# A change to a kernel

A Trainium2 kernel in Tile for eight cores. Each change is traced through the code before it is run; then its result is given, and at the end why.

## The inputs

From the reference program:

~~~python
D_MODEL = 1024
BATCH = 1
SEQ = 2048
DEPTH = 1
MIX_WIDTH = D_MODEL
ATT_WIDTH = MIX_WIDTH // 2
RWKV_WIDTH = MIX_WIDTH - ATT_WIDTH
HD_ATT = 64
H_ATT = ATT_WIDTH // HD_ATT
HD_RWKV = 64
H_RWKV = RWKV_WIDTH // HD_RWKV
Q_LORA = 256
KV_LATENT = 128
IDX_HEADS = 8
IDX_DIM = 64
TOPK_MAX = 256
Q_BLOCK = 128
NUM_BUCKETS = 32
MAX_DISTANCE = 128
DECAY_LORA = 64
AAA_LORA = 64
GATE_LORA = 160
GN_EPS = 64e-5
ATT_COLS = Q_LORA + KV_LATENT + IDX_DIM + IDX_HEADS
RWKV_COLS = 3 * RWKV_WIDTH + DECAY_LORA + AAA_LORA + GATE_LORA
IN_COLS = ATT_COLS + RWKV_COLS
D_FF = -(-8 * D_MODEL // 768) * 256
NORM_EPS = 1e-6
kernel_name = "hybrid_dsa_rwkv7_sandwich_adaln"
~~~

The reference program's inputs, by name, type and shape, before any split over the cores:

~~~text
x: bfloat16 [1, 2048, 1024]
c: bfloat16 [1, 1024]
rel_bias: bfloat16 [32, 8]
ada_w: bfloat16 [1, 1024, 6144]
ada_b: bfloat16 [1, 6144]
mix_pre_norm: bfloat16 [1, 1024]
mix_post_norm: bfloat16 [1, 1024]
ffn_pre_norm: bfloat16 [1, 1024]
ffn_post_norm: bfloat16 [1, 1024]
w_in: bfloat16 [1, 1024, 2280]
q_norm: bfloat16 [1, 256]
w_uq: bfloat16 [1, 256, 8, 64]
w_idx_q: bfloat16 [1, 256, 8, 64]
kv_norm: bfloat16 [1, 128]
idx_k_norm: bfloat16 [1, 64]
w_uk: bfloat16 [1, 8, 128, 64]
w_uv: bfloat16 [1, 8, 128, 64]
mu_shift: bfloat16 [1, 1824]
w0: bfloat16 [1, 512]
w_decay_up: bfloat16 [1, 64, 512]
a0: bfloat16 [1, 512]
w_aaa_up: bfloat16 [1, 64, 512]
w_gate_up: bfloat16 [1, 160, 512]
k_k: bfloat16 [1, 512]
k_a: bfloat16 [1, 512]
r_k: bfloat16 [1, 8, 64]
ln_x_gain: bfloat16 [1, 512]
ln_x_bias: bfloat16 [1, 512]
w_out: bfloat16 [1, 1024, 1024]
w_ffn_gate: bfloat16 [1, 1024, 2816]
w_ffn_up: bfloat16 [1, 1024, 2816]
w_ffn_down: bfloat16 [1, 2816, 1024]
~~~

## The kernel

This version passes the check below. Parts that the changes do not touch are left out, as marked.

~~~python
import contextlib
import ml_dtypes
import numpy as np
import concourse.bass as bass
import concourse.tile as tile
from concourse import mybir
from concourse.libnrt import PhysicalAddress, get_dma_mask_from_physical, logical_to_physical_core_id
from concourse.kernels.custom_comms.mesh import tile_mesh_allgather_device, tile_mesh_alltoall_device
F32 = mybir.dt.float32
BF = mybir.dt.bfloat16
FH = mybir.dt.float16
FR = mybir.dt.float32r
AF = mybir.ActivationFunctionType
OP = mybir.AluOpType
AX = mybir.AxisListType
GROUPS = [list(range(8))]
ALL8 = ("core_a", "core_b", "hbm")
NBIS = 13
DFF = 2816
NFT = DFF // 128
def input_shard_spec():
    return {"ada_w": (None, None, ALL8), "ada_b": (None, ALL8)}
def _t5_bucket(rel):
    nf = np.maximum(rel, 1).astype(np.float32)
    large = 16 + (np.log(nf / np.float32(16)) / np.float32(np.log(8.0)) * np.float32(16)).astype(np.int32)
    return np.where(rel < 16, rel, np.minimum(large, 31))
def _consts():
# ... lines 28 to 38 left out
    D = np.zeros((128, 8, 128))
# ... lines 40 to 43 left out
    E = np.zeros((128, 16))
    E[p, p % 16] = 1
    cols["E"] = E
    F = np.zeros((128, 8))
# ... lines 48 to 63 left out
class Arena:
    def __init__(self, pool, base, size):
        self.pool, self.cur, self.end, self.tags = pool, base, base + size, {}
    def __call__(self, shape, dt, name, tag=None, bufs=1, size=0):
        tag = tag or name
        if tag not in self.tags:
            n = mybir.dt.size(dt)
            for d in shape[1:]:
                n *= d
            n = max(size, (n + 31) // 32 * 32)
            self.tags[tag] = self.cur, bufs
            self.cur += n * bufs
            assert self.cur <= self.end, (name, self.cur, self.end)
        off, bufs = self.tags[tag]
        return self.pool.tile(shape, dt, name=name, tag=tag, bufs=bufs, offset=off)
def kernel(tc, ins, outs):
    with contextlib.ExitStack() as es:
        _kernel(tc, ins, outs, es)
def _kernel(tc, ins, outs, es):
    nc = tc.nc
    pid = nc.sync.partition_id()
    V, S, G, PE = nc.vector, nc.scalar, nc.gpsimd, nc.tensor
    dma = nc.sync.dma_start
    def mm(out, lhsT, rhs, start, stop):
        PE.matmul(out, lhsT, rhs, start=start, stop=stop, skip_group_check=True)
# ... lines 89 to 108 left out
    KB = 1024
# ... lines 110 to 134 left out
    PSB = {"ps": (0, 4), "wide": (0, 2), "acc": (8192, 1), "tp": (10240, 1), "r": (12288, 2), "acc2": (12288, 1), "tp2": (14336, 1)}
    def ps(tag="ps", dt=F32):
        off, bufs = PSB[tag]
        n = (512 if dt == F32 else 1024) * (2 if tag == "wide" else 1)
        return pp.tile([128, n], dt, name="ps_" + tag, tag=tag, bufs=bufs, offset=off)
# ... lines 140 to 196 left out
    def K(name):
        a, n = coff[name]
        return kb[:, a:a + n]
# ... lines 200 to 210 left out
    def rsqrt(out, in_):
        n = 1
        for d in in_.shape[1:]:
            n *= d
        G.tensor_tensor(out, in_, nhalf[:in_.shape[0], :n], op=OP.pow)
    def C(name, i=0, n=1):
        part, o = pos[name]
        return cv[:, 128 * part + o + i:128 * part + o + i + n]
    def row_stat(src, npart, ncol, inv_n, eps, out, tag):
        junk = cp([128, 1024], BF, "junk", bufs=1)
        S.activation(junk[:npart, :ncol], src, AF.Square, accum_out=out)
        V.tensor_scalar(out, out, inv_n, eps, op0=OP.mult, op1=OP.add)
        rsqrt(out, out)
    def rst(tag="rs", bufs=4):
        return cp([128, 1], F32, tag, bufs=bufs)
    def norm_x(xt, tag):
        rs = rst(tag, 1)
        row_stat(xt, 128, 1024, 1.0 / 1024, 1e-6, rs[:], tag)
        xn = qsB([128, 1024], F32, "xn" + tag)
        V.tensor_scalar(xn[:], xt, rs[:], None, op0=OP.mult)
        return xn
# ... lines 232 to 279 left out
    def load_cv(part):
        pst2 = ps("tp", BF)
        PE.transpose(pst2[:, :128], vrow[part][:], identb)
        V.tensor_copy(cv[:, 128 * part:128 * part + 128], pst2[:, :128])
        if part == 0:
            V.tensor_copy(cvb[:], pst2[:, :16])
# ... lines 286 to 473 left out
    def bcast_rows(col, nm):
        o = cp([128, 1024], BF, nm)
        for q in range(2):
            p = ps()
            for k in range(4):
                dg = cp([128, 128], FH, "dg", bufs=2)
                V.tensor_scalar(dg[:], identb, col[:, 4 * q + k:4 * q + k + 1], None, op0=OP.mult)
                mm(p[:, 128 * k:128 * k + 128], K("ones"), dg[:], True, True)
            S.copy(o[:, 512 * q:512 * q + 512], p[:])
        return o
    gmv = bcast_rows(g_m, "gmv")
    gfv = bcast_rows(g_f, "gfv")
    def proj(i, m):
        p = ps("r")
        for kt in range(8):
            mm(p[:m, 0:257], wrk[:, kt, 128 * i:128 * i + m], hc_hi[:, kt, :], kt == 0, kt == 7)
        return p
    omu = cp([128, 15], F32, "omu")
    V.tensor_scalar(omu[:], C("mu_shift", 0, 15), -1.0, 1.0, op0=OP.mult, op1=OP.add)
    def shifted(i, m, out):
        p = proj(i, m)
        s1 = ew([128, 257], F32, "s1", bufs=1)
        S.activation(s1[:m], p[:m, 0:257], AF.Copy, scale=C("mu_shift", i)[:m])
        V.scalar_tensor_tensor(out, p[:m, 1:257], omu[:m, i:i + 1], s1[:m, 0:256], op0=OP.mult, op1=OP.add)
# ... lines 498 to 512 left out
    GC = cp([128, 4, 4], F32, "GC")
# ... lines 514 to 519 left out
    CD = -0.5 * float(np.exp(-0.5))
# ... lines 521 to 525 left out
    L = rkB(A4, F32, "L")
# ... lines 527 to 561 left out
    G.tensor_tensor(f2(lp), f2(L), f2(ld), op=OP.subtract)
# ... lines 563 to 585 left out
    G.tensor_tensor(c4(Bh), c4(Btl), gcb, op=OP.mult)
    G.tensor_tensor(c4(Kh), c4(Kt), gcb, op=OP.mult)
    for a in range(4):
        V.tensor_scalar(rkk[:, a, :], r_[:, a, :], C("r_k", a), None, op0=OP.mult)
    G.tensor_tensor(f2(rkk), f2(rkk), f2(k2), op=OP.mult)
# ... lines 591 to 608 left out
    PQ = rkP([64, 4, 8, 128], BF, "PQ")
    DG = cr([128, 2, 8, 64], BF, "DG")
# ... lines 611 to 620 left out
    def v4(p):
        return p[:].rearrange("p (a n) -> p a n", a=4)
    P4 = [128, 4, 128]
    grp = {}
    def chunk_group(cpi, par):
# ... lines 626 to 630 left out
        def four(f):
            p = ps(ptag)
            for a in range(4):
                f(p[:, 128 * a:128 * a + 128], a)
            return p
        def masked(lh, rh, mask, dst):
            p = four(lambda o, a: mm(o, sl(lh, a), sl(rh, a), True, True))
            V.tensor_tensor(dst[:], v4(p), K(mask).unsqueeze(1).to_broadcast(P4), op=OP.mult)
            return dst
        gi = 2 * cpi + par
        NT = masked(Btl, At, "mup", cr(P4, BF, "NT0", bufs=2))
        N = cr(P4, BF, "N0", bufs=2)
# ... lines 643 to 647 left out
        X = crx(P4, BF, f"X{cpi}", bufs=4)
# ... lines 649 to 654 left out
        for k in range(6):
# ... lines 656 to 661 left out
            X = Xn
            if k < 5:
# ... lines 664 to 666 left out
                if k < 4:
# ... lines 668 to 670 left out
                    N = Nn
                NT = NTn
# ... lines 673 to 689 left out
        FT = rkC([64, 4, 128], BF, f"FT{gi}")
# ... lines 691 to 696 left out
    def chunk_pair(cpi):
        gens = [chunk_group(cpi, par) for par in range(2)]
        while gens:
            for g in list(gens):
                if next(g, 1):
                    gens.remove(g)
# ... lines 703 to 722 left out
    def keyaps(base, k0, n):
        r = []
        k = k0
        while k < k0 + n:
            if k % 256 == 0 and k0 + n - k >= 256:
                m = (k0 + n - k) // 256
                r.append((k - k0, 256 * m, kvg[:, k // 256:k // 256 + m, base:base + 256]))
                k += 256 * m
            else:
                r.append((k - k0, 128, kvg[:, k // 256, base + k % 256:base + k % 256 + 128]))
                k += 128
        return r
# ... lines 735 to 737 left out
    def idx_scores(t):
# ... lines 739 to 757 left out
        B = Bs[:, t:t + 1]
# ... lines 759 to 763 left out
    def bisect(t):
        ZE, ZS = 1e-26, 2.0 ** -88
# ... lines 766 to 770 left out
        B = Bs[:, t:t + 1]
        stp = cp([128, 32], F32, f"stp{t}")
        def junk():
            return scA([128, 2048], BF, "cjunk1", tag="cjunk") if t else bj0([128, 1024], BF, "cjunk0")
        def count():
            jk = junk()
            if t:
                jka = scA([128, 2048], BF, "cjunk2", tag="sc2")
                S.activation(jka[:, :na], score[t][:, nd:], AF.Sign, bias=tt_[:], scale=-1.0, accum_out=sgn[:])
            V.tensor_scalar(jk[:, :nd], score[t][:, :nd], tt_[:], 0.0, op0=OP.is_ge, op1=OP.add, accum_out=cnt[:])
            if t:
                V.scalar_tensor_tensor(cnt[:], cnt[:], 2.0, sgn[:], op0=OP.mult, op1=OP.subtract)
# ... lines 783 to 839 left out
    XB = cs([64, 8, 128], BF, "XB", bufs=2)
    G.memset(XB[:, :, 64:128], 0.0)
    G.tensor_copy(XB[:, :, 0:64], ident32[0:64, 0:64].unsqueeze(1).to_broadcast([64, 8, 64]))
    for c in range(4):
# ... lines 844 to 851 left out
        XB = XBn
# ... lines 853 to 881 left out
        for h in range(8):
            a, par = h // 2, h % 2
            X, RbT, RkT, FT = grp[cpi, par]
            mm(p[:, 64 * h:64 * h + 64], RkT[:, a, :], tokV[:, cpi, a, 64 * par:64 * par + 64], True, False)
            mm(p[:, 64 * h:64 * h + 64], RbT[:, a, :], X[:, a, 64:128], False, False)
            for e in range(2):
                mm(p[64 * e:64 * e + 64, 64 * h:64 * h + 64], FT[:, a, 64 * e:64 * e + 64], Sc[:, 2 * cpi + e, 64 * h:64 * h + 64], False, e == 1)
        pys.append(p)
    for cpi in range(2):
        p = pys[cpi]
        p8 = p[:].rearrange("p (h i) -> p h i", h=8)
        mean = cp([128, 8], F32, "gmean", bufs=2)
        V.tensor_reduce(mean[:], p8, axis=AX.X, op=OP.add, negate=True)
        V.tensor_scalar(mean[:], mean[:], 1.0 / 64, None, op0=OP.mult)
        yc = cs([128, 8, 64], F32, "yc", tag="stg")
        V.tensor_tensor(yc[:], p8, mean[:].unsqueeze(2).to_broadcast([128, 8, 64]), op=OP.add)
        sq = cs([128, 8, 64], F32, "sq", tag="Sall")
        S.activation(sq[:], yc[:], AF.Square)
        va = cp([128, 8], F32, "gva", bufs=2)
        V.tensor_reduce(va[:], sq[:], axis=AX.X, op=OP.add)
        V.tensor_scalar(va[:], va[:], 1.0 / 64, 64e-5, op0=OP.mult, op1=OP.add)
        rsqrt(va[:], va[:])
        yn = cs([128, 8, 64], FH, "yn", tag="XB")
        V.tensor_tensor(yn[:], yc[:], va[:].unsqueeze(2).to_broadcast([128, 8, 64]), op=OP.mult)
        pt = ps("r", FH)
        for a in range(4):
            PE.transpose(pt[:, 128 * a:128 * a + 128], yn[:, 2 * a:2 * a + 2, :].rearrange("p h i -> p (h i)"), ident16[:])
        y = cs([128, 4, 128], FH, "y", tag="st_my")
        for a in range(4):
            S.activation(y[:, a, :], pt[:, 128 * a:128 * a + 128], AF.Identity, bias=C("ln_x_bias", a), scale=C("ln_x_gain", a))
        V.tensor_tensor(y[:], y[:], bv[:, :, 128 * cpi:128 * cpi + 128], op=OP.add)
        V.tensor_tensor(yr_my[:, :, :, 16 * cpi:16 * cpi + 16].rearrange("p s a m -> p a m s"), y[:].rearrange("p a (m s) -> p a m s", s=8), gT[:, :, 128 * cpi:128 * cpi + 128].rearrange("p a (m s) -> p a m s", s=8), op=OP.mult)
    yrT = cp([128, 8, 4, 32], BF, "yrT")
    tile_mesh_alltoall_device(tc, yrT[:].rearrange("p s a m -> p s (a m)"), yr_my[:].rearrange("p s a m -> p s (a m)"), replica_groups=GROUPS)
    yrc = attw([128, 4, 256], BF, "yrc")
    G.tensor_copy(yrc[:].rearrange("p a (s m) -> p a s m", s=8), yrT[:].rearrange("p s a m -> p a s m"))
    oT = attw([128, 8, 256], FH, "oT")
    yT = attw([128, 4, 256], BF, "yT")
    osbs = []
    def attention(t, j):
        nb = 8 * t + j + 1
        n = 128 * nb
        nu = t + 1
        nms = cp([128, 2], F32, "nms", bufs=3)
        sms = cp([128, 2], F32, "sms", bufs=3)
        sfx = ""
        ops = ps("acc" + sfx)
        for un in range(nu):
            k0 = 1024 * un
            nk = min(1024, n - k0)
            p = ps("wide")
            for c0 in range(0, nk, 512):
                w = min(512, nk - c0)
                for o, ww, ap in keyaps(0, k0 + c0, w):
                    mm(p[:, c0 + o:c0 + o + ww], qaT[:, t, j, :], ap, o == 0, False)
                b0 = max(n - 256, k0 + c0, 0)
                b1 = k0 + c0 + w
                if b1 > b0:
                    mm(p[:, b0 - k0:b1 - k0], ident16[:], Bt[:, b0 - (n - 256):b1 - (n - 256)], False, False)
                mm(p[:, c0:c0 + w], K("R")[:, 128 * j:128 * j + 128], maskn[t][:, k0 + c0:k0 + c0 + w], False, True)
            V.tensor_reduce(nms[:, un:un + 1], p[:, 0:nk], axis=AX.X, op=OP.max, negate=True)
            pr = wk2([128, 1024], FH, "pr", bufs=3)
            S.activation(pr[:, 0:nk], p[:, 0:nk], AF.Exp, bias=nms[:, un:un + 1], accum_out=sms[:, un:un + 1])
            pt = ps("tp" + sfx, FH)
            for b in range(nk // 128):
                PE.transpose(pt[:, 128 * b:128 * b + 128], pr[:, 128 * b:128 * b + 128], ident16[:])
            pT = wk2([128, 1024], FH, "pT", bufs=3)
            if (2 * j + un) % 3:
                V.tensor_copy(pT[:, 0:nk], pt[:, 0:nk])
            else:
                S.copy(pT[:, 0:nk], pt[:, 0:nk])
            for b in range(nk // 128):
                kb_ = k0 // 128 + b
                mm(ops[:, 128 * un:128 * un + 128], pT[:, 128 * b:128 * b + 128], kvg[:, kb_ // 2, 256 + 128 * (kb_ % 2):384 + 128 * (kb_ % 2)], un == 0 and b == 0, b == nk // 128 - 1)
        osb = cp([128, 128], FH, "osb", bufs=6)
        osbs.append(osb)
        wn = cp([128, 2], F32, "wn", bufs=3)
        if nu == 1:
            V.reciprocal(wn[:, 0:1], sms[:, 0:1])
            V.tensor_scalar(osb[:], ops[:, 0:128], wn[:, 0:1], None, op0=OP.mult)
        else:
            nm = cp([128, 1], F32, "nm", bufs=3)
            V.tensor_reduce(nm[:], nms[:], axis=AX.X, op=OP.min)
            S.activation(wn[:], nms[:], AF.Exp, bias=nm[:], scale=-1.0)
            V.tensor_tensor(sms[:], sms[:], wn[:], op=OP.mult)
            V.tensor_reduce(nm[:], sms[:], axis=AX.X, op=OP.add)
            V.reciprocal(nm[:], nm[:])
            V.tensor_scalar(wn[:], wn[:], nm[:], None, op0=OP.mult)
            o0 = cp([128, 128], F32, "o0", bufs=2)
            S.activation(o0[:], ops[:, 0:128], AF.Copy, scale=wn[:, 0:1])
            V.scalar_tensor_tensor(osb[:], ops[:, 128:256], wn[:, 1:2], o0[:], op0=OP.mult, op1=OP.add)
        if j % 4 == 3:
            pt = ps("tp" + sfx, FH)
            for q in range(4):
                PE.transpose(pt[:, 128 * q:128 * q + 128], osbs[q][:], ident16[:])
            S.activation(oT[:, :, 128 * t + 16 * j - 48:128 * t + 16 * j + 16].rearrange("p h (q i) -> p h q i", q=4), pt[:, 0:512].rearrange("p (q h i) -> p h q i", q=4, h=8), AF.Copy, scale=C("kv_norm"))
            del osbs[:]
    def out_heads(t):
        for a in range(4):
            p = ps()
            for e in range(2):
                mm(p[64 * e:64 * e + 64, 0:128], wuv[:, 2 * a + e, :], oT[:, 2 * a + e, 128 * t:128 * t + 128], True, True)
            S.copy(yT[:, a, 128 * t:128 * t + 128], p[:, 0:128])
    for j in range(8):
        attention(0, j)
    out_heads(0)
    x1 = fwA([128, 2, 1024], F32, "x1")
    hfT = fwA([128, 8, 256], FH, "hfT")
    wo = ins["w_out"][0].rearrange("(k p) c -> p k c", p=128)
    wots = []
    for k in range(0, 8, 2):
        wot = fwX([128, 2, 1024], BF, "wot", bufs=4)
        dma(out=wot[:], in_=wo[:, k:k + 2, :])
        wots.append(wot)
    def post(pq, resid, gv, out):
        ss = cp([128, 2], F32, "ss2", bufs=2)
        junk = cp([128, 1024], BF, "junk", bufs=1)
        for q in range(2):
            S.activation(junk[:, 0:512], pq[q][:], AF.Square, accum_out=ss[:, q:q + 1])
        tmps = [fwA([128, 512], F32, "tmp", bufs=2) for q in range(2)]
        for q in range(2):
            V.tensor_tensor(tmps[q][:], pq[q][:], gv[:, 512 * q:512 * q + 512], op=OP.mult)
        V.tensor_tensor(ss[:, 0:1], ss[:, 0:1], ss[:, 1:2], op=OP.add)
        V.tensor_scalar(ss[:, 0:1], ss[:, 0:1], 1.0 / 1024, 1e-6, op0=OP.mult, op1=OP.add)
        r = rst("rsp", 2)
        rsqrt(r[:], ss[:, 0:1])
        for q in range(2):
            V.scalar_tensor_tensor(out[:, 512 * q:512 * q + 512], tmps[q][:], r[:], resid[:, 512 * q:512 * q + 512], op0=OP.mult, op1=OP.add)
    def mix_out(t):
        ptag = "ps" if t else "r"
        pmx = [ps(ptag), ps(ptag)]
        for k in range(8):
            l = yT[:, k, 128 * t:128 * t + 128] if k < 4 else yrc[:, k - 4, 128 * t:128 * t + 128]
            for q in range(2):
                mm(pmx[q][:], l, wots[k // 2][:, k % 2, 512 * q:512 * q + 512], k == 0, k == 7)
        post(pmx, xi[:, t, :], gmv, x1[:, t, :])
        rs = rst("rsx", 2)
        row_stat(x1[:, t, :], 128, 1024, 1.0 / 1024, 1e-6, rs[:], "rsx")
        xn = fwA([128, 1024], FH, "x1n")
        V.tensor_scalar(xn[:], x1[:, t, :], rs[:], None, op0=OP.mult)
        p = ps(ptag, FH)
        for k in range(8):
            PE.transpose(p[:, 128 * k:128 * k + 128], xn[:, 128 * k:128 * k + 128], ident16[:])
        for k in range(8):
            if k % 2:
                V.tensor_scalar(hfT[:, k, 128 * t:128 * t + 128], p[:, 128 * k:128 * k + 128], s_f[:, k:k + 1], modv[:, 24 + k:25 + k], op0=OP.mult, op1=OP.add)
            else:
                S.activation(hfT[:, k, 128 * t:128 * t + 128], p[:, 128 * k:128 * k + 128], AF.Identity, scale=s_f[:, k:k + 1], bias=modv[:, 24 + k:25 + k])
    mix_out(0)
    wgv = ins["w_ffn_gate"][0].rearrange("(k p) c -> p k c", p=128)
    wuv_ = ins["w_ffn_up"][0].rearrange("(k p) c -> p k c", p=128)
    wdv = ins["w_ffn_down"][0].rearrange("(k p) c -> p k c", p=128)
    actT = fwD([128, NFT, 256], FH, "actT")
    wts = []
    def after_yr(T):
        G.tensor_copy(T, yrT[0:1, 7, 0, 0:8])
    for f in range(0, NFT, 2):
        wg2 = fwW([128, 8, 256], BF, "wg2", tag="ws", bufs=10)
        if f < 10:
            after_yr(wg2[0:1, 0, 0:8])
        dma(out=wg2[:], in_=wgv[:, :, 128 * f:128 * f + 256])
        wu2 = fwW([128, 8, 256], BF, "wu2", tag="ws", bufs=10)
        if f < 10:
            after_yr(wu2[0:1, 0, 0:8])
        dma(out=wu2[:], in_=wuv_[:, :, 128 * f:128 * f + 256])
        wd2 = fwD([128, 2, 1024], BF, "wd2", tag="wd2", bufs=11)
        after_yr(wd2[0:1, 0, 0:8])
        G.dma_start(out=wd2[:], in_=wdv[:, f:f + 2, :])
        wts.append((wg2, wu2, wd2))
    def gate_up(f, c0, nc_, ptag="ps"):
        wg2, wu2, wd2 = wts[f // 2]
        e = f % 2
        p = ps(ptag)
        for kt in range(8):
            mm(p[:, 0:nc_], wg2[:, kt, 128 * e:128 * e + 128], hfT[:, kt, c0:c0 + nc_], kt == 0, kt == 7)
        for kt in range(8):
            mm(p[:, 256:256 + nc_], wu2[:, kt, 128 * e:128 * e + 128], hfT[:, kt, c0:c0 + nc_], False, kt == 7)
        sl_ = fwA([128, 256], F32, "sl_", bufs=3)
        S.activation(sl_[:, :nc_], p[:, 0:nc_], AF.Tanh, scale=0.5)
        V.scalar_tensor_tensor(sl_[:, :nc_], sl_[:, :nc_], 1.0, p[:, 0:nc_], op0=OP.add, op1=OP.mult)
        V.scalar_tensor_tensor(actT[:, f, c0:c0 + nc_], sl_[:, :nc_], 0.5, p[:, 256:256 + nc_], op0=OP.mult, op1=OP.mult)
    def down(f, t, pf):
        for q in range(2):
            mm(pf[q][:], actT[:, f, 128 * t:128 * t + 128], wts[f // 2][2][:, f % 2, 512 * q:512 * q + 512], f == 0, f == NFT - 1)
    attention(1, 0)
    attention(1, 1)
    attention(1, 2)
    attention(1, 3)
    attention(1, 4)
    attention(1, 5)
    attention(1, 6)
    attention(1, 7)
    NF0 = 10
    NFL = NFT - 10
    for f in range(NF0):
        gate_up(f, 0, 128, "r")
    out_heads(1)
    mix_out(1)
    pf0 = [ps("acc"), ps("tp")]
    for f in range(NF0):
        gate_up(f, 128, 128)
        down(f, 0, pf0)
    for f in range(NF0, NFL):
        gate_up(f, 0, 256)
        down(f, 0, pf0)
    for f in range(NFL, NFT):
        gate_up(f, 0, 128)
        down(f, 0, pf0)
    og = [[fwO([128, 8, 512], BF, "og00"), fwO([128, 8, 512], BF, "og01")], [fwO([128, 8, 512], BF, "og10"), fwP([128, 8, 512], BF, "og11")]]
    for q in range(2):
        G.memset(og[1][q][:], 0.0)
    ob0 = fwA([128, 1024], BF, "ob0", tag="x1n")
    post(pf0, x1[:, 0, :], gfv, ob0[:])
    for f in range(NFL, NFT):
        gate_up(f, 128, 128)
    pf1 = [ps("r"), ps("r")]
    for q in range(2):
        for f in range(NFT):
            mm(pf1[q][:], actT[:, f, 128:256], wts[f // 2][2][:, f % 2, 512 * q:512 * q + 512], f == 0, f == NFT - 1)
    ov = outs[0].rearrange("o (t q r) d -> q t (o r) d", t=2, r=8)
    def broadcast(t, ob):
        with tc.collective(replica_groups=GROUPS, shared_outs=[og[t][0][:], og[t][1][:]], sems=2) as cc:
            for q in range(2):
                cc.remote_dma_broadcast_einops(og[t][q][:], ob[:, 512 * q:512 * q + 512], remote_sem=cc.sems[q], repeat="R p f -> S p R f")
            for q in range(2):
                cc.wait_inc(cc.sems[q], 16, acquire=[og[t][q][:]])
    def send_to_root(t, ob):
        with tc.collective(replica_groups=GROUPS, shared_outs=[og[t][0][:], og[t][1][:]], sems=2) as cc:
            for arm in tc.SwitchCoreId([mybir.EngineType.Pool], n=256):
                rank = arm.logical % 8
                phys = [logical_to_physical_core_id(arm.logical - rank + r, arm.node_id_4, trn_type="TRN2") for r in range(8)]
                masks = [get_dma_mask_from_physical(p, phys[0]) for p in phys]
                root = PhysicalAddress.from_phys(phys[0], node_id=arm.node_id_4)
                for q in range(2):
                    cc.remote_dma(og[t][q][:, rank, :], ob[:, 512 * q:512 * q + 512], remote_sem=cc.sems[q], pid=root.pnc, routing_id=root.rid, dma_engine_mask=masks[rank])
                if rank == 0:
                    for q in range(2):
                        cc.wait_inc(cc.sems[q], sum(bin(m).count("1") for m in masks), acquire=[og[t][q][:]])
    broadcast(0, ob0)
    for q in range(2):
        dma(out=ov[:, 0, :, 512 * q:512 * q + 512], in_=og[0][q][:])
    ob1 = fwA([128, 1024], BF, "ob1", tag="x1n")
    post(pf1, x1[:, 1, :], gfv, ob1[:])
    send_to_root(1, ob1)
    for q in range(2):
        dma(out=ov[:, 1, :, 512 * q:512 * q + 512], in_=og[1][q][:])
~~~

## The check

Each version is built for the chip and then run in the instruction-level simulator with its race detector on. The run must end, and the outputs must be finite and agree with the reference within bounds. A version can fail by a data race, a semaphore race, a deadlock, NaN or inf, wrong values, a read of memory that it has not written, or a refusal by the build. The simulator fills memory that was never written with NaN and refuses most reads of bytes that still belong to an earlier tile. Tile gives a tile its slot at its first write; tiles of one tag take their slots in the order in which the code first writes them, while other ready work may be reordered; a deadlock over slots is found when the kernel is built.

## Change 1, to the kernel above

~~~diff
--- before.py
+++ after.py
@@ -1079,8 +1079,9 @@
     mix_out(1)
     pf0 = [ps("acc"), ps("tp")]
     for f in range(NF0):
+        down(f, 0, pf0)
+    for f in range(NF0):
         gate_up(f, 128, 128)
-        down(f, 0, pf0)
     for f in range(NF0, NFL):
         gate_up(f, 0, 256)
         down(f, 0, pf0)
@@ -1088,8 +1089,6 @@
         gate_up(f, 0, 128)
         down(f, 0, pf0)
     og = [[fwO([128, 8, 512], BF, "og00"), fwO([128, 8, 512], BF, "og01")], [fwO([128, 8, 512], BF, "og10"), fwP([128, 8, 512], BF, "og11")]]
-    for q in range(2):
-        G.memset(og[1][q][:], 0.0)
     ob0 = fwA([128, 1024], BF, "ob0", tag="x1n")
     post(pf0, x1[:, 0, :], gfv, ob0[:])
     for f in range(NFL, NFT):
~~~

### Trace

1. Hunk by hunk.
 - Hunk 1, in the block after `mix_out(1)`: `down(f, 0, pf0)` for f in `range(NF0)` now has its own loop ahead of the loop of `gate_up(f, 128, 128)`. It touches PSUM tags "acc" and "tp" (`pf0`), tag "ps", `actT`, `hfT`, `wg2`, `wu2` and `wd2`.
 - Hunk 2: the two `G.memset(og[1][q][:], 0.0)` are removed. It touches the four `og` tiles, of which `og10` is in `fwO` and `og11` in `fwP`, each [128, 8, 512] BF.

2. Hunk 1, does `down` read `actT` before it is written? `down(f, 0, pf0)` reads `actT[:, f, 0:128]`. Those columns come from `for f in range(NF0): gate_up(f, 0, 128, "r")`, which stands before `out_heads(1)`. For f = 0, 5 and 9 the write of columns 0:128 is traced before the read. Columns 128:256, written by the moved-later `gate_up(f, 128, 128)`, are not read by `down` at t = 0. Closed by that earlier loop.

3. Hunk 1, accumulation. NFT = 2816 // 128 = 22, NF0 = 10, NFL = 12. The `down` calls run f = 0..9, then 10..11, then 12..21. `start` is true at f = 0 only and `stop` at f = 21 only, so the order of summation into `pf0` is unchanged. "acc" is at byte 8192 (bank 4) and "tp" at 10240 (bank 5); "ps" takes banks 0..3. No `start` of a `gate_up` falls in bank 4 or 5, so the `has_written` bits of `pf0` survive. This agrees with the Trainium skill's page on PSUM: a starting matmul clears only the bank that it writes.

4. Hunk 1, slots. Does `pf0` taking "acc" and "tp" earlier create a cycle? The last earlier users are `ops` and `pt` of `attention(1, 7)`, read into `osb` and `oT`, and `out_heads(1)` uses only "ps". None of these waits on a `down`. The first writes of "acc" and "tp" are still at f = 0, after attention, and "ps" keeps its order since `down` allocates nothing. The weights `wts[0..4]` needed by `gate_up(f, 128, 128)` hold "ws" slots; a later `ws` tile waits for that reader, and the tiles' writers are all issued earlier in code. With 22 "ws" tiles in 10 slots, tiles 10 and 11 (f = 10) reuse the slots of f = 0 once `gate_up(0, 128, 128)` finishes. That call needs `hfT`, not weights of f = 10. `wd2` has 11 slots for 11 tiles, so `down` waits on no slot recycled within that tag. No cycle is visible.

5. Hunk 1, coverage of `actT[:, f, 128:256]`: f = 0..9 from the new second loop, 10..11 from `gate_up(f, 0, 256)`, 12..21 from the loop after `post(pf0, ...)`. All 22 precede the `pf1` matmuls. Closed.

6. Hunk 2, who writes `og[1][q]` now? The only remaining writer is `send_to_root(1, ob1)`. For arm with rank r, `cc.remote_dma(og[t][q][:, rank, :], ..., pid=root.pnc, routing_id=root.rid, ...)` targets the root, `phys[0]`. On core 0, ranks 0..7 fill slices 0..7 of both tiles, and `cc.wait_inc` waits for the sum over all masks. The root's [128, 8, 512] is complete.

7. On cores 1..7, no transfer names them as destination, and the `wait_inc` stands under `if rank == 0`. Nothing on these cores writes a byte of `og[1][0]` or `og[1][1]`. Is the later read also limited to the root? The final loop is `dma(out=ov[:, 1, :, 512 * q:512 * q + 512], in_=og[1][q][:])`, outside any rank test, so every core executes it. On core 3, for instance, it reads 8 × 512 × 2 = 8192 bytes per partition from each tile, with zero of them written.

8. Does `shared_outs=[og[t][0][:], og[t][1][:]]` close it? It declares the tiles to the collective and can satisfy the build's tracking of a writer, but it moves no data on cores 1..7. The bytes under `og10` and `og11` therefore hold either an earlier tile of the arena, whose read is refused, or the NaN fill. The arena bases of `fwO` and `fwP` are left out, so which of the two applies is open; both are reads of memory this tile never wrote.

9. Contrast with t = 0: `broadcast(0, ob0)` uses `remote_dma_broadcast_einops` with pattern "R p f -> S p R f", and every core waits 16 on each semaphore. `og[0]` had no memset and needs none. The removed memset was the only local fill for the root-only exchange.

10. Weighing: hunk 1 is sound, closed by the earlier `gate_up(f, 0, 128, "r")` loop and the unchanged f order. Hunk 2 leaves seven cores copying unwritten `og[1]` tiles to the output on every schedule. The forecast is a read of unwritten or stale memory at the last output DMAs; a NaN in those cores' outputs is the lesser alternative.

Verdict before the run: it reads memory that it has not written, or goes out of bounds (chance of passing: 7 in 100).

### Result

The version read memory that it had not written, or went out of bounds.

~~~text
concourse.bass_interp.WorkerFailure: Worker process crashed during simulation: 2 (exit code 1), 3 (exit code 1), 4 (exit code 1), 5 (exit code 1), 6 (exit code 1)
Worker 2 raised RuntimeError: Attempt to read data for sbuf tensor og10_4516 (id: 647) accessed memory that's potentially conflicting with
- maskn1_1616 (line 78, id: 248)
- yrc_2807 (line 78, id: 426)
- oT_2809 (line 78, 
~~~

## Trying a fix

Steps 7 and 8 found it. Worker 2's refused tensor, `og10_4516` (id 647), is `og[1][0]`; its bytes still belong to `maskn1_1616` (id 248), `yrc_2807` (id 426) and `oT_2809`, where the message is cut. The removed fill must return for both q.

~~~diff
--- before.py
+++ after.py
@@ -1090,4 +1090,6 @@
         down(f, 0, pf0)
     og = [[fwO([128, 8, 512], BF, "og00"), fwO([128, 8, 512], BF, "og01")], [fwO([128, 8, 512], BF, "og10"), fwP([128, 8, 512], BF, "og11")]]
+    for q in range(2):
+        G.memset(og[1][q][:], 0.0)
     ob0 = fwA([128, 1024], BF, "ob0", tag="x1n")
     post(pf0, x1[:, 0, :], gfv, ob0[:])
~~~

Each core again writes all 8 x 512 elements per partition of `og10` and `og11`, so the seven non-root cores store zeros and the root's slices land after the fill. The order of the fill and the exchange is that of the passing kernel. The moved `down` loop stays; it allocates nothing and keeps f = 0..21. A fault hidden behind the first one is the only risk left, and a small one. Chance of passing: 95 in 100.

The patched version passed the check.

The run confirms that filling both tiles ends the refused read with the `down` loop moved ahead; the patched version was not run on a chip. It cures the fault and adds no order beyond that of the first kernel. It gives up hunk 2 whole. The patched version is the first kernel with hunk 1 alone, so its pass bears out hunk 1 in the simulator; the order that the forecast gives the root's slices was not tested apart.

## Why change 1 failed

The rule comes from the check's description: the simulator refuses most reads of bytes that still belong to an earlier tile. Before the change, the memset wrote every byte on every core. It supplies zeros, not results: the rows of t = 1 on cores 1 to 7 are zero in the passing kernel too, so their values evidently do not count. On a chip the DMA would likely copy leftover bytes there and the root's result would stand (not run).

The trace in hindsight. The forecast was right; step 7 decided it, with step 6 naming the sole writer. The patched version bears this out.

Step 1 is false in "It touches the four `og` tiles": the removed lines fill only `og[1][0]` and `og[1][1]`. Step 4 is false in "reuse the slots of f = 0 once `gate_up(0, 128, 128)` finishes": `wts[0]` also serves f = 1, so release needs `gate_up(1, 128, 128)` too. The absence of a cycle stands. Step 6 is false in "`cc.wait_inc` waits for the sum": it executes nothing, and this core's later accesses of the acquired tile wait. Step 9 is false in "every core waits 16": 16 is declared, and later reads and writes of `og[0][q]` wait.

Step 8 left stale bytes or NaN fill open because the arena bases are left out; the message settles stale bytes for `og10`.

To carry over. When a local fill is removed from a buffer whose transfers go only to one core, list for each other core who writes it before any read outside the rank test.
